# A change to a kernel

A Trainium2 kernel in raw Bass. Each change is traced through the code before it is run; then its result is given, and at the end why.

## The inputs

From the reference program:

~~~python
D_MODEL = 1024
BATCH = 1
SEQ = 512
DEPTH = 2
DEC_BATCH = 8
DEC_SEQ = 4
PAST_LEN = 2048
PAGE_SIZE = 128
N_MIXERS = 2
N_ATTN_LAYERS = (DEPTH + 1) // 2
N_CONV_LAYERS = DEPTH // 2
HEAD_DIM = 64
N_HEADS = D_MODEL // HEAD_DIM
N_KV_HEADS = 4
GQA_GROUP = N_HEADS // N_KV_HEADS
WINDOW = 128
BLOCK = WINDOW
WIN_BUF = min(WINDOW, PAST_LEN)
CONV_WIDTH = 31
D_CONV = D_MODEL
N_GROUPS = 4
EXPERTS_PER_GROUP = 8
N_EXPERTS = N_GROUPS * EXPERTS_PER_GROUP
TOP_K_IN_GROUP = 2
D_EXPERT = D_MODEL // 4
EPS = 1e-6
NEG_INF = -1e30
kernel_name = 'hybrid_swa_sink_conformer_hmoe_step'
_drawn_inputs = setup_inputs
def setup_inputs(seed: int = 0) -> dict:
    key = jax.random.key(seed)
    ks = jax.random.split(key, 32)
    f32 = jnp.float32
    def nrm(k, shape, scale):
        return jax.random.normal(k, shape, f32) * scale
    qkv_out = (N_HEADS + 2 * N_KV_HEADS) * HEAD_DIM
    return {
        'x_prompt': nrm(ks[0], (BATCH, SEQ, D_MODEL), 1.0),
        'x_sample': nrm(ks[1], (DEC_BATCH, DEC_SEQ, D_MODEL), 1.0),
        'cache_k': nrm(ks[2], (N_ATTN_LAYERS, DEC_BATCH, WIN_BUF, N_KV_HEADS, HEAD_DIM), 1.0),
        'cache_v': nrm(ks[3], (N_ATTN_LAYERS, DEC_BATCH, WIN_BUF, N_KV_HEADS, HEAD_DIM), 1.0),
        'state_conv': nrm(ks[4], (N_CONV_LAYERS, DEC_BATCH, CONV_WIDTH - 1, D_CONV), 1.0),
        'w_qkv': nrm(ks[5], (N_ATTN_LAYERS, D_MODEL, qkv_out), D_MODEL ** -0.5),
        'w_o': nrm(ks[6], (N_ATTN_LAYERS, N_HEADS * HEAD_DIM, D_MODEL), (N_HEADS * HEAD_DIM) ** -0.5),
        'attn_sinks': nrm(ks[7], (N_ATTN_LAYERS, N_HEADS), 0.5),
        'w_pw1': nrm(ks[8], (N_CONV_LAYERS, D_MODEL, 2 * D_CONV), D_MODEL ** -0.5),
        'b_pw1': nrm(ks[9], (N_CONV_LAYERS, 2 * D_CONV), 0.02),
        'w_dw': nrm(ks[10], (N_CONV_LAYERS, CONV_WIDTH, D_CONV), CONV_WIDTH ** -0.5),
        'b_dw': nrm(ks[11], (N_CONV_LAYERS, D_CONV), 0.02),
        'conv_ln_g': 1.0 + nrm(ks[12], (N_CONV_LAYERS, D_CONV), 0.02),
        'conv_ln_b': nrm(ks[13], (N_CONV_LAYERS, D_CONV), 0.02),
        'w_pw2': nrm(ks[14], (N_CONV_LAYERS, D_CONV, D_MODEL), D_CONV ** -0.5),
        'b_pw2': nrm(ks[15], (N_CONV_LAYERS, D_MODEL), 0.02),
        'norm_mix_g': 1.0 + nrm(ks[16], (DEPTH, D_MODEL), 0.02),
        'norm_ffn_g': 1.0 + nrm(ks[17], (DEPTH, D_MODEL), 0.02),
        'w_group_router': nrm(ks[18], (DEPTH, D_MODEL, N_GROUPS), D_MODEL ** -0.5),
        'b_group_router': nrm(ks[19], (DEPTH, N_GROUPS), 0.01),
        'w_expert_router': nrm(ks[20], (DEPTH, D_MODEL, N_EXPERTS), D_MODEL ** -0.5),
        'b_expert_router': nrm(ks[21], (DEPTH, N_EXPERTS), 0.01),
        'w_gate': nrm(ks[22], (DEPTH, N_EXPERTS, D_MODEL, D_EXPERT), D_MODEL ** -0.5),
        'w_up': nrm(ks[23], (DEPTH, N_EXPERTS, D_MODEL, D_EXPERT), D_MODEL ** -0.5),
        'w_down': nrm(ks[24], (DEPTH, N_EXPERTS, D_EXPERT, D_MODEL), D_EXPERT ** -0.5),
        'final_norm_g': 1.0 + nrm(ks[25], (D_MODEL,), 0.02),
    }
def setup_inputs(seed=0):
    import zlib
    import numpy as np
    out = dict(_drawn_inputs(seed))
    spreads = {}
    factors = {}
    for name, (base, spread) in spreads.items():
        noise = np.random.default_rng([zlib.crc32(name.encode()), seed]).standard_normal(out[name].shape)
        drawn = base * np.exp(spread * noise) if base else spread * noise
        out[name] = jnp.asarray(drawn.astype(out[name].dtype))
    for name, factor in factors.items():
        out[name] = (out[name] * factor).astype(out[name].dtype)
    return out
~~~

## The kernel

This version passes the check below. Parts that the changes do not touch are left out, as marked.

~~~python
from contextlib import ExitStack
import numpy as np
import concourse.bass as bass
from concourse import mybir
from concourse.alu_op_type import AluOpType as ALU
F32 = mybir.dt.float32
F32R = mybir.dt.float32r
I32 = mybir.dt.int32
U32 = mybir.dt.uint32
ACT = mybir.ActivationFunctionType
AX_X = mybir.AxisListType.X
ds = bass.ds
P = 128
D = 1024
KT = D // P
NP, NB, NQ = 512, 8, 4
NS = NB * NQ
T = NP + NS
TH = T // 2
NT = 5
H, HKV, DH = 16, 4, 64
G4 = H // HKV
WIN = 128
CW = 31
HIST = CW - 1
SEG = HIST + NQ
UW = HIST + NP + NB * SEG
# ... lines 28 to 40 left out
V_MIX, V_FFN, V_BA, V_BG, V_BDW, V_LNG, V_LNB, V_BPW2, V_DW = 0, 2, 4, 5, 6, 7, 8, 9, 10
NV = V_DW + CW
PE_TAPS = 3
ACT_TAPS = 8
END_TAPS = 10
assert ACT_TAPS % 4 == 0
def rows_of(t):
    return P if t < 4 else NS
class Steps:
    def __init__(self, eng, sem, start=0):
        self.eng, self.sem, self.start, self.n = eng, sem, start, 0
# ... lines 52 to 61 left out
def after(eng, sem, n):
    if not (isinstance(n, int) and n <= 0):
        eng.wait_ge(sem, n)
def settle(eng, sem):
    eng.sem_inc(sem, 1)
def hybrid_step(nc, x_prompt, x_sample, cache_k, cache_v, state_conv, w_qkv, w_o, attn_sinks,
# ... lines 68 to 72 left out
    def sb(name, shape, dt=F32):
        return ctx.enter_context(nc.sbuf_tensor(name, shape, dt))
    in_use = []
    def sem(name):
        in_use.append(nc.alloc_semaphore(name))
        return in_use[-1]
# ... lines 79 to 82 left out
    with ctx:
        ps = ctx.enter_context(nc.psum_tensor("ps", [P, 8, 512], F32))
        x_T = sb("x_T", [P, KT, T])
        at = {}
# ... lines 87 to 92 left out
        areaA = sb("areaA", [P, KT * T])
        at["B"] = nc.sbuf_base
        areaB = sb("areaB", [P, KT * UW])
# ... lines 96 to 99 left out
        ident = sb("ident", [P, P])
        ones = sb("ones", [P, P])
        before = sb("before", [P, P])
        slot_no = sb("slot_no", [P, CAP])
        chan = sb("chan", [P, KT, NV])
# ... lines 105 to 115 left out
        def halves(name, shape, area, first=0):
# ... lines 117 to 123 left out
        eps_col = small[:, 0:1]
# ... lines 125 to 130 left out
        NK = WIN + NS
# ... lines 132 to 135 left out
        half = lambda a: a.rearrange("p (c t) -> p c t", c=2)
# ... lines 137 to 146 left out
        def first_columns(sp, name, w, at):
            columns_landed[name] = [nc.alloc_semaphore(f"{name}_weights_landed{s}") for s in range(2)]
            for s in range(2):
                sp.dma_start(wring[:, s], columns(w, at[s])).then_inc(columns_landed[name][s], 16)
# ... lines 151 to 158 left out
        def load_down(sp, l, e, s):
            sp.dma_start(ring_down(s), rows_by_partition(w_down, l, e)).then_inc(down_landed[l][s], 16)
# ... lines 161 to 167 stand in the diff
            o_high = halves("o_high", [P, KT, T], "ring", 13888)
            o_low = halves("o_low", [P, KT, T], "S")
            w = w_halves_A
            junk = scratch[:, 12352:13376]
            sq = areaB[:, 0:2 * T].rearrange("p (b t) -> p b t", b=2)
# ... lines 173 to 186 left out
            s_probs = h_flat[:, NB * NK:2 * NB * NK].rearrange("p (b s) -> p b s", b=NB)
            s_p_T = h_flat[:, 2560:3584].rearrange("p (b r) -> p b r", b=NB)
# ... lines 189 to 199 left out
                                axis=1).astype(np.float32)
            pick_dram = nc.inline_tensor(pick, "head_pick").ap()
# ... lines 202 to 207 stand in the diff
            w_high = [sem(f"mix_w_high{s}") for s in range(2)]
            w_ready = [sem(f"mix_w_ready{s}") for s in range(2)]
# ... lines 210 to 212 left out
            squared, rooted, inverted, diag_ready = sem("mix_squared"), sem("mix_rooted"), sem("mix_inverted"), sem("mix_diag_ready")
# ... lines 214 to 219 left out
            scored, top_step, topped, exped = sem("scored"), sem("top_step"), sem("topped"), sem("exped")
            sunk, sunk_exped, totalled, norm_step, normed = sem("sunk"), sem("sunk_exped"), sem("totalled"), sem("norm_step"), sem("normed")
            inv_step = sem("inv_step")
            probs_turned, probs_kept, mixed = sem("probs_turned"), sem("probs_kept"), sem("mixed")
            o_high_done, o_ready = sem("o_high_done"), sem("o_ready")
            s_scored, s_step, s_shifted, s_exped = sem("sample_scored"), sem("sample_step"), sem("sample_shifted"), sem("sample_exped")
            s_turned, s_new_turned, s_kept, s_new_kept = sem("sample_turned"), sem("sample_new_turned"), sem("sample_kept"), sem("sample_new_kept")
            s_mixed, s_normed = sem("sample_mixed"), sem("sample_normed")
            s_o_turned, s_o_kept, s_o_high, s_o_ready = sem("sample_o_turned"), sem("sample_o_kept"), sem("sample_o_high"), sem("sample_o_ready")
            added = [sem(f"w_o_added{s}") for s in range(2)]
# ... lines 230 to 233 left out
            score_bank = lambda a, n: ps[:, 2 + a, (n % 2) * 256:(n % 2 + 1) * 256]
            turned_bank = lambda n: ps[:, 4 + n % 2, :].rearrange("p (a c q) -> p a c q", a=2, c=2)
# ... lines 236 to 242 stand in the diff
            landed_by = lambda i: 32 * min(i // 2 + 1, 5) + 64 * max(i // 2 - 4, 0)
            def load_weights(sp, i):
# ... lines 245 to 249 left out
                elif i < Q0:
                    src = columns(w_qkv[0], 1024 + i * P)
                    for a in range(2):
                        sp.dma_start(wring[:, s, 4 * a:4 * a + 4], src[:, 4 * a:4 * a + 4]).then_inc(w_landed[s], 16)
# ... lines 254 to 258 left out
            with nc.Block() as block:
                @block.sync
                def _(sp):
                    for t in range(NT):
                        src = x_prompt2[t * P:(t + 1) * P, :] if t < 4 else x_sample2
                        sp.dma_start(x_in[0:rows_of(t), t, :], src).then_inc(x_landed[t], 16)
# ... lines 265 to 276 left out
                    for new, old in ((k_sample, cache_k), (v_sample, cache_v)):
                        sp.dma_start(new[0, :, 0:WIN - NQ].rearrange("b s g d -> b s (g d)"),
                                     old[0, :, NQ:WIN].rearrange("b s g d -> b s (g d)")).then_inc(kv_stored, 16)
# ... lines 280 to 352 left out
                    a.wait()
# ... lines 354 to 363 stand in the diff
                        if t >= 3:
                            pe.wait_ge(x_kept, t - 2)
                        for k in range(KT):
                            mm = pe.transpose(ps[:, b + k // 4, (k % 4) * P:(k % 4) * P + r],
                                              x_in[0:r, t, k * P:(k + 1) * P], ident[0:r, 0:r])
                        mm.then_inc(x_turned, 1)
                    TERMS = ((0, x_high), (0, x_low), (1, x_high))
                    def project(i, bank, ks, cs=(0, 1)):
                        s = i % 2
                        for k in ks:
                            for which, x in TERMS:
                                for c in cs:
                                    mm = pe.matmul(ps[:, bank + c, 0:TH], w[:, s, which, k, :], x[:, k, c * TH:(c + 1) * TH],
                                                   start=(k == 0 and which == 0 and x is x_high), stop=(k == KT - 1 and which == 1))
                        return mm
                    pe.wait_ge(x_ready, 3)
# ... lines 380 to 385 stand in the diff
                    pe.wait_ge(w_ready[1], 1)
                    project(1, 0, range(KT)).then_inc(projected[1], 1)
                    pe.wait_ge(diag_ready, NT)
                    pe.wait_ge(vals_kept, 1)
# ... lines 390 to 428 left out
                    def score(j, hf):
# ... lines 430 to 434 left out
                        for n in (2 * hf, 2 * hf + 1):
                            for a in range(2):
                                lo = DH * a
# ... lines 438 to 440 left out
                    def turn(j, n):
                        pe.wait_ge(normed, 4 * j + n + 1)
                        after(pe, probs_kept, 4 * j + n - 1)
                        for a in range(2):
                            for c in halves_of(n):
                                mm = pe.transpose(turned_bank(n)[:, a, c, :], probs[:, j % 2, n, a, c * P:(c + 1) * P], ident[:, :])
                        mm.then_inc(probs_turned, 1)
                    def mix(j, n):
                        pe.wait_ge(probs_kept, 4 * j + n + 1)
                        if n == 0:
                            after(pe, o_ready, j)
                            if j == 0:
                                pe.wait_ge(sink_ready, 5)
                        for c in halves_of(n):
                            for a in range(2):
                                g = 2 * (j // 4) + a
                                mm = pe.matmul(ps[DH * a:DH * a + DH, 6, n * P:(n + 1) * P], v_rows[:, n - 1 + c, g * DH:(g + 1) * DH],
                                               p_T[:, (4 * j + n) % 3, a, c, :], start=(c == halves_of(n)[0]), stop=(c == 1))
                        mm.then_inc(mixed, 1)
                    def sample_scores():
                        pe.wait_ge(q_kept, 8)
                        pe.wait_ge(k_kept, 2)
                        for b in range(NB):
                            for new in range(2):
                                for g in range(HKV):
                                    lo, m = DH * (g % 2), g // 2
                                    q = s_q_new[lo:lo + DH, b].rearrange("p k t -> p (k t)")
                                    keys = k_T[lo:lo + DH, m, NP:T] if new else s_keys_T[lo:lo + DH, b, m, :]
                                    at = slice(WIN, NK) if new else slice(0, WIN)
# ... lines 470 to 481 stand in the diff
                    def sample_mix():
                        pe.wait_ge(s_kept, 1)
                        pe.wait_ge(s_new_kept, 1)
                        pe.wait_ge(vcache_landed, 16)
                        for new in range(2):
                            for b in range(NB):
                                for g in range(HKV):
                                    out = ps[32 * g:32 * g + 32, 7, b * DH:(b + 1) * DH]
                                    rows = s_pn_T[:, b, 32 * g:32 * g + 32] if new else s_p_T[:, b, 32 * g:32 * g + 32]
                                    vals = v_rows[0:NS, 4, g * DH:(g + 1) * DH] if new else s_val_rows[:, b, g * DH:(g + 1) * DH]
                                    mm = pe.matmul(out, rows, vals, start=(new == 0 and b == 0), stop=(new == 1 and b == NB - 1))
                        mm.then_inc(s_mixed, 1)
# ... lines 494 to 500 stand in the diff
                        nxt = Q0 + j + 1
                        score(j, 0)
                        if j >= 2:
                            mix(j - 2, 3)
# ... lines 505 to 513 left out
                        if j >= 1:
                            mix(j - 1, 0)
                            turn(j - 1, 2)
                        if j < 7:
                            project(nxt, 0, range(4, KT)).then_inc(projected[nxt % 2], 1)
                        if j >= 1:
# ... lines 520 to 558 stand in the diff
                        back(n, 1).then_inc(projected[n % 2], 1)
                    for n in range(2, KT):
                        back(n, 0)
                        back(n, 1).then_inc(projected[n % 2], 1)
# ... lines 563 to 565 left out
                @block.scalar
                def _(act):
# ... lines 568 to 574 stand in the diff
                        nc.scalar.activation(x_T[:, :, t * P:t * P + r],
                                             ps[:, b:b + 2, :].rearrange("p b (k t) -> p (b k) t", t=P)[:, :, 0:r],
                                             ACT.Copy).then_inc(x_kept, 1)
                    def x_highs(t):
                        r = rows_of(t)
                        act.wait_ge(x_gain_done, t + 1)
                        nc.scalar.activation(x_high[:, :, t * P:t * P + r], x_gained[:, t % 2, :, 0:r], ACT.Copy).then_inc(x_high_done, 1)
                    def high(i):
# ... lines 583 to 585 left out
                        nc.scalar.activation(w[:, s, 0], wring[:, s], ACT.Copy).then_inc(w_high[s], 1)
# ... lines 587 to 595 left out
                    nc.scalar.activation(v_halves[:, 0], w_v, ACT.Copy).then_inc(v_high, 1)
# ... lines 597 to 602 left out
                    nc.scalar.activation(rstd_cols, ssq, ACT.Sqrt, scale=1.0 / D, bias=eps_col).then_inc(rooted, 1)
                    act.wait_ge(spread, 1)
                    nc.scalar.activation(rstd_row[:, 0:NP], ps[:, 6, :], ACT.Copy).then_inc(rstd_kept, 1)
                    nc.scalar.activation(rstd_row[:, NP:T], ps[:, 7, 0:NS], ACT.Copy).then_inc(rstd_kept, 1)
                    for t in range(NT):
                        r = rows_of(t)
                        act.wait_ge(v_projected, t + 1)
                        nc.scalar.activation(v_rows[0:r, t, :], ps[0:r, 2 + t % 2, 0:256], ACT.Copy,
                                             scale=rstd_cols[0:r, t:t + 1]).then_inc(v_kept, 1)
# ... lines 612 to 615 left out
                    for r in range(4):
                        act.wait_ge(keys_turned, r + 1)
                        nc.scalar.activation(s_keys_T[:, 2 * r:2 * r + 2].rearrange("p b m s -> p (b m s)"), ps[:, 6 + r % 2, :],
                                             ACT.Copy).then_inc(keys_kept, 1)
                    def exps(j, hf):
                        act.wait_ge(topped, 2 * j + hf + 1)
# ... lines 622 to 629 left out
                    def sink_exps(j):
                        act.wait_ge(sunk, j + 1)
                        nc.scalar.activation(gap[:, j % 2], gap[:, j % 2], ACT.Exp, scale=0.125).then_inc(sunk_exped, 1)
                    def keep(j, n):
# ... lines 634 to 637 left out
                        nc.scalar.activation(p_T[:, i % 3, :, c:2, :], turned_bank(n)[:, :, c:2, :], ACT.Copy).then_inc(probs_kept, 1)
                    def keep_out_high(j):
                        act.wait_ge(mixed, 4 * j + 4)
                        nc.scalar.activation(o_high[:, j, 0:NP], ps[:, 6, :], ACT.Copy).then_inc(o_high_done, 1)
# ... lines 642 to 655 left out
                    for b in range(NB):
                        if b == 0:
                            act.wait_ge(s_shifted, 2)
                        nc.scalar.activation(s_probs[:, b, :], s_probs[:, b, :], ACT.Exp, scale=0.125, bias=s_nbias[:, b:b + 1],
                                             accum_out=s_total[:, b:b + 1]).then_inc(s_exped, 1)
                        if b in (2, 4):
                            keep(7, (b - 2) // 2)
# ... lines 663 to 672 stand in the diff
                        if n + 2 < KT:
                            high(O0 + n + 2)
                        act.wait_ge(added[n % 2], n // 2 + 1)
                        if n >= 2:
                            act.wait_ge(summed, n - 1)
# ... lines 678 to 686 stand in the diff
                        after(v, x_ready, t - 1)
                        v.tensor_tensor(x_gained[:, t % 2, :, 0:r], x_T[:, :, t * P:t * P + r],
                                        chan[:, :, V_MIX:V_MIX + 1].to_broadcast([P, KT, r]), ALU.mult).then_inc(x_gain_done, 1)
                    def x_lows(t):
                        r = rows_of(t)
                        v.wait_ge(x_high_done, t + 1)
                        at = slice(t * P, t * P + r)
# ... lines 694 to 700 left out
                    for t in range(1, NT):
                        gain(t)
                        x_lows(t - 1)
                        if t == 3:
# ... lines 705 to 710 stand in the diff
                    v.reciprocal(rstd_cols, rstd_cols).then_inc(inverted, 1)
                    v.wait_ge(inverted, 1)
                    for t in range(NT):
                        r = rows_of(t)
# ... lines 715 to 723 left out
                    def keep_q(j):
# ... lines 725 to 727 left out
                        v.tensor_tensor(half(q_T[:, j % 2, :]), ps[:, 0:2, 0:TH], half(rstd_row[:, :]), ALU.mult).then_inc(norm_step, 1)
                        v.wait_ge(norm_step, j + 1)
                        v.tensor_copy(s_q_new[:, :, j, :], q_T[:, j % 2, NP:T].rearrange("p (b t) -> p b t", b=NB)).then_inc(q_kept, 1)
                    def tops(j, hf):
# ... lines 732 to 745 left out
                        v.tensor_scalar(nbias[:, j % 2, c], top[:, j % 2, c], -0.125, None, ALU.mult).then_inc(topped, 1)
                    def sink_gap(j):
                        v.tensor_tensor(gap[:, j % 2], sinks[:, j, :], top[:, j % 2], ALU.subtract).then_inc(sunk, 1)
                    def normalise(j):
# ... lines 750 to 753 left out
                        v.reciprocal(inv[:, j % 2], total[:, j % 2]).then_inc(inv_step, 1)
# ... lines 755 to 760 left out
                    def keep_out_low(j):
                        v.wait_ge(o_high_done, j + 1)
                        v.tensor_tensor(o_low[:, j, 0:NP], ps[:, 6, :], o_high[:, j, 0:NP].bitcast(F32), ALU.subtract).then_inc(o_ready, 1)
# ... lines 764 to 774 left out
                    v.tensor_copy(ks_out, ps[0:NS, 7, 256:512]).then_inc(k_kept, 1)
# ... lines 776 to 791 left out
                    for b in range(0, NB, 3):
                        n = min(3, NB - b)
                        rows = ps[:, (0, 1, 7)[b // 3], 0:n * NK].rearrange("p (b s) -> p b s", s=NK)
                        s.done(v.tensor_tensor(s_probs[:, b:b + n, :], rows, s_bias[:, b:b + n, :], ALU.add))
                    s.wait()
                    s.link(v.tensor_reduce(s_top, s_probs, AX_X, ALU.max))
# ... lines 798 to 818 stand in the diff
                        v.tensor_copy(s_o[lo:lo + DH, 4 * m:4 * m + 4, :].rearrange("p i (b t) -> p i b t", t=NQ),
                                      rows.rearrange("p b (i t) -> p i b t", i=G4)).then_inc(s_o_kept, 1)
                    v.wait_ge(s_o_high, 1)
# ... lines 822 to 828 stand in the diff
                        if n == 3:
                            v.wait_ge(route_landed[0], 64)
                            v.tensor_tensor(w_route[:, :, :], w_route[:, :, :], chan[:, :, V_FFN:V_FFN + 1].to_broadcast([P, KT, NR]),
                                            ALU.mult).then_inc(route_scaled[0], 1)
        std, rstd = areaS[:, 0:T], areaS[:, T:2 * T]
        def norm_stage(name, prefetch=None):
            sq = areaS[:, 2 * T:4 * T].rearrange("p (b t) -> p b t", b=2)
            squared, used, rooted = sem(name + "_squared"), sem(name + "_used"), sem(name + "_rooted")
            with nc.Block() as block:
# ... lines 838 to 842 left out
                def _(act):
                    for k in range(KT):
                        if k >= 2:
                            act.wait_ge(used, k - 1)
                        nc.scalar.activation(sq[:, k % 2, :], x_T[:, k, :], ACT.Square).then_inc(squared, 1)
                    act.wait_ge(used, KT)
                    nc.scalar.activation(half(std), ps[:, 0:2, 0:TH], ACT.Sqrt, scale=1.0 / D,
                                         bias=eps_col).then_inc(rooted, 1)
                    act.wait_ge(rooted, 1)
# ... lines 852 to 911 left out
        def project_back_stage(name, w, w_halves, operand, norm, offset, l, rows_stored, stores):
            sq = areaB[:, 0:2 * T].rearrange("p (b t) -> p b t", b=2)
# ... lines 914 to 916 left out
            added = [sem(f"{name}_added{s}") for s in range(2)]
            squared, summed = sem(f"{name}_squared"), sem(f"{name}_summed")
            inverted, scaled, out = sem(f"{name}_inverted"), sem(f"{name}_scaled"), sem(f"{name}_operand_ready")
            route_landed[l], route_scaled[l] = sem(f"route_weights_landed{l}"), sem(f"route_weights_scaled{l}")
            with nc.Block() as block:
# ... lines 922 to 940 left out
                def _(pe):
# ... lines 942 to 948 stand in the diff
                        cols.multiply(pe, s, 0, first=s == 0)
                    def turn(n):
                        for s in range(2):
                            pe.wait_ge(added[s], n)
                            cols.multiply(pe, s, n)
                            sums(2 * n + s - 2, s, isinstance(n, int) and n == 1 and s == 0, False)
# ... lines 955 to 960 left out
                def _(v):
                    if norm:
                        v.reciprocal(ln_std, ln_std).then_inc(inverted, 1)
                    if norm:
                        v.wait_ge(inverted, 1)
                    def scale(k):
                        v.tensor_tensor(operand[:, k, :], operand[:, k, :], ln_std, ALU.mult).then_inc(scaled, 1)
                    cols.x_lows(v, operand, scale if norm else None)
                    def add(n, last):
                        for s in range(2):
# ... lines 971 to 974 left out
                            v.scalar_tensor_tensor(xs, ps[:, 2 * s:2 * s + 2, 0:TH], off, xs,
                                                   ALU.add, ALU.add).then_inc(added[s], 1)
# ... lines 977 to 985 left out
                def _(act):
                    cols.high(act, 0, 0)
                    for k in range(KT):
                        if norm:
                            act.wait_ge(scaled, k + 1)
                            nc.scalar.activation(operand[:, k, :], operand[:, k, :], ACT.Silu,
                                                 scale=chan[:, k, V_LNG:V_LNG + 1], bias=chan[:, k, V_LNB:V_LNB + 1]).then_inc(out, 1)
# ... lines 993 to 995 left out
                    def square(n, first, last):
                        for s in range(2):
                            if not last:
                                cols.high(act, s, n + 1)
                            act.wait_ge(added[s], n + 1)
# ... lines 1001 to 1008 left out
        def conv_stage():
# ... lines 1010 to 1017 left out
            inverted, scaled = sem("mix1_inverted"), sem("mix1_scaled")
# ... lines 1019 to 1035 left out
            with nc.Block() as block:
# ... lines 1037 to 1046 left out
                def _(pe):
# ... lines 1048 to 1061 left out
                    def taps(k, b, early, final=False):
# ... lines 1063 to 1070 left out
                        if final:
                            pe.wait_ge(end_diag_ready, END_TAPS)
                            for j in range(END_TAPS):
                                at = CW - END_TAPS + j
# ... lines 1075 to 1231 left out
        def layernorm_stage():
# ... lines 1233 to 1239 left out
            sq = areaS[:, 2048:2048 + 2 * T].rearrange("p (b t) -> p b t", b=2)
            centred, squared, summed = sem("ln_centred"), sem("ln_squared"), sem("ln_summed")
            rooted = sem("ln_rooted")
            with nc.Block() as block:
# ... lines 1244 to 1274 left out
                def _(act):
                    for k in range(KT):
# ... lines 1277 to 1279 left out
                        nc.scalar.activation(sq[:, k % 2, :], c_T[:, k, :], ACT.Square).then_inc(squared, 1)
                    act.wait_ge(summed, KT)
                    nc.scalar.activation(half(ln_std), ps[:, 2:4, 0:TH], ACT.Sqrt, scale=1.0 / D, bias=eps_col).then_inc(rooted, 1)
                    act.wait_ge(rooted, 1)
# ... lines 1284 to 1302 left out
        final_gain, final_gain_landed = areaC[:, 3 * D:4 * D], nc.alloc_semaphore("final_gain_landed")
# ... lines 1304 to 1326 left out
        def table_matmuls(pe, match_ready, j, table_made, bank):
            for c in range(2 * NT):
                pe.wait_ge(match_ready, 2 * NT * j + c + 1)
                for a in range(2):
                    mm = pe.matmul(table(bank)[a * CAP:(a + 1) * CAP, :], match[:, c, :], tagged[c // NT][:, c % NT, :],
# ... lines 1332 to 1338 stand in the diff
            h_out = areaB[:, 2048:2048 + 3 * D].rearrange("p (b n) -> p b n", b=3)
            logits_T = areaB[:, 5120:5120 + T - 256]
            rooted, logits_T_done, logits_T_kept = sem(f"rooted{l}"), sem(f"logits_T_done{l}"), sem(f"logits_T_kept{l}")
            logits_done, turned = sem(f"logits_done{l}"), sem(f"x_turned{l}")
            filled, step, exped = sem(f"route_filled{l}"), sem(f"route_step{l}"), sem(f"route_exped{l}")
            dif_ready, choice_ready, ranked = sem(f"route_dif_ready{l}"), sem(f"choice_ready{l}"), sem(f"ranked{l}")
# ... lines 1345 to 1351 stand in the diff
                @block.sync
# ... lines 1353 to 1372 left out
                def _(pe):
                    pe.wait_ge(route_scaled[l], 1)
                    for k in range(KT):
                        for c in range(2):
# ... lines 1377 to 1391 stand in the diff
                            mm = pe.transpose(ps[0:r, b + k // 4, (k % 4) * P:(k % 4 + 1) * P],
                                              h_T[:, k, t * P:t * P + r], ident[:, :])
                        mm.then_inc(turned, 1)
                    pe.wait_ge(logits_T_kept, 2)
                    for t in range(NT):
                        r, lo, at = rows_of(t), 64 * (t // 2 > 0), (t - 2 * (t // 2 > 0)) * P
# ... lines 1398 to 1404 left out
                    for u in range(NT):
                        mm = pe.matmul(ps[:, 3, (u + 1) * NE:(NT + 1) * NE].rearrange("p (t e) -> p t e", e=NE), ones[:, :],
                                       taken[:, u:u + 1, :].to_broadcast([P, NT - u, NE]), start=False, stop=(u == NT - 1))
                    mm.then_inc(ranked, 1)
# ... lines 1409 to 1415 stand in the diff
                        if t >= 3:
                            act.wait_ge(h_stored[t % 3], 16)
                        by_part = ps[0:r, b:b + 2, :].rearrange("p c n -> p (c n)").rearrange("t (p k) -> t k p", k=KT)
                        nc.scalar.activation(h_out[0:r, t % 3, :].rearrange("t (k p) -> t k p", k=KT), by_part,
                                             ACT.Copy, scale=rstd[0:r, t:t + 1]).then_inc(h_scaled, 1)
# ... lines 1421 to 1427 stand in the diff
                    nc.scalar.activation(g_exp, g_exp, ACT.Exp).then_inc(exped, 1)
# ... lines 1429 to 1431 left out
                def _(v):
# ... lines 1433 to 1435 left out
                    for k in range(KT):
# ... lines 1437 to 1445 stand in the diff
                        r = rows_of(t)
                        s.done(v.scalar_tensor_tensor(logits[0:r, t, :], route_rows(t)[0:r, :], rstd[0:r, t:t + 1], b_rows[0:r, :],
# ... lines 1448 to 1632 left out
                    def turn(x):
                        pe.wait_ge(gathered[x.s], 16 * x.q + 16)
                        after(pe, turned_kept, x.e - 1)
                        turn_rows(pe, x.s, x.odd).then_inc(turned, 1)
# ... lines 1637 to 1834 left out
                        def mix(t):
                            r = rows_of(t)
                            v.wait_ge(first_scaled, t + 1)
                            v.scalar_tensor_tensor(x_rows[0:r, t, :], pairs[0:r, t, 1, :], weight[0:r, NT + t:NT + t + 1],
                                                   x_rows[0:r, t, :], ALU.mult, ALU.add).then_inc(mixed, 1)
# ... lines 1840 to 1949 left out
    for i, shape in enumerate(_OUTS):
# ... lines 1951 to 1954 left out
~~~

## The check

Each version is built for the chip and then run in the instruction-level simulator with its race detector on. The run must end, and the outputs must be finite and agree with the reference within bounds. A version can fail by a data race, a semaphore race, a deadlock, NaN or inf, wrong values, a read of memory that it has not written, or a refusal by the build. The simulator fills memory that was never written with NaN and refuses most reads of bytes that still belong to an earlier tile.

## Change 1, to the kernel above

~~~diff
--- before.py
+++ after.py
@@ -161,7 +161,7 @@
         w_q = w_qkv[0][:, 0:1024].rearrange("(k p) (m a i c) -> m a i p k c", p=P, m=2, a=2, i=G4)
         def attention_stage():
             x_in = areaS[:, :].rearrange("p (t d) -> p t d", t=NT)
-            vals = areaA[0:NV, 0:D]
+            vals = areaB[0:NV, 0:D]
             x_high = halves("mix_x_high", [P, KT, T], "h_T")
             x_low = halves("mix_x_low", [P, KT, T], "C")
             v_halves = halves("v_halves", [P, 2, KT, 256], "ring", 8256)
@@ -202,6 +202,7 @@
             row_dram = nc.inline_tensor(row_vals, "row_values").ap()
             x_landed = [sem(f"x_landed{t}") for t in range(NT)]
             vals_landed, const_step, vals_turned, vals_kept = sem("vals_landed"), sem("const_step"), sem("vals_turned"), sem("vals_kept")
+            gain_landed, gain_turned, gain_kept = sem("gain_landed"), sem("gain_turned"), sem("gain_kept")
             x_turned, x_kept, x_gain_done = sem("x_turned"), sem("x_kept"), sem("x_gain_done")
             x_high_done, x_ready = sem("x_high_done"), sem("x_ready")
             w_landed = [sem(f"mix_w_landed{s}") for s in range(2)]
@@ -236,7 +237,7 @@
             keys_from = lambda n: P if n == 0 else 0
             halves_of = lambda n: (1,) if n == 0 else (0, 1)
             col = lambda a, n: 4 * (n // 2) + 2 * a + n % 2
-            out_banks = lambda n: 4 * (n % 2)
+            out_banks = lambda n: slice(2 + n % 2, 5 + n % 2, 2)
             s_scores = lambda b: ps[:, (0, 1, 7)[b // 3], (b % 3) * NK:(b % 3 + 1) * NK]
             Q0, O0, NW = 2, 10, 18
             w_back = w_o[0].rearrange("(m a i c) n -> m a c i n", m=2, a=2, i=G4)
@@ -354,10 +355,10 @@
                 @block.tensor
                 def _(pe):
                     pe.wait_ge(const_step, 9)
-                    pe.wait_ge(vals_landed, 8 * 16)
+                    pe.wait_ge(gain_landed, 16)
                     for k in range(KT):
-                        mm = pe.transpose(ps[:, 7, k * NV:(k + 1) * NV], vals[:, k * P:(k + 1) * P], ident[0:NV, 0:NV])
-                    mm.then_inc(vals_turned, 1)
+                        mm = pe.transpose(ps[:, 7, 2 * k:2 * k + 2], vals[0:2, k * P:(k + 1) * P], ident[0:2, 0:2])
+                    mm.then_inc(gain_turned, 1)
                     for t in range(NT):
                         r, b = rows_of(t), 2 * (t % 3)
                         pe.wait_ge(x_landed[t], 16)
@@ -380,6 +381,11 @@
                     pe.wait_ge(x_kept, 3)
                     pe.wait_ge(w_ready[0], 1)
                     project(0, 4, range(KT), (0,))
+                    pe.wait_ge(vals_landed, 7 * 16)
+                    pe.wait_ge(gain_kept, 1)
+                    for k in range(KT):
+                        mm = pe.transpose(ps[:, 7, k * NV:(k + 1) * NV], vals[:, k * P:(k + 1) * P], ident[0:NV, 0:NV])
+                    mm.then_inc(vals_turned, 1)
                     pe.wait_ge(x_ready, NT)
                     pe.wait_ge(x_kept, NT)
                     project(0, 4, range(KT), (1,)).then_inc(projected[0], 1)
@@ -470,12 +476,13 @@
                                     mm = pe.matmul(s_scores(b)[32 * g:32 * g + 32, at], q, keys, start=True, stop=True)
                         mm.then_inc(s_scored, 1)
                     def sample_turn():
-                        pe.wait_ge(topped, 16)
-                        pe.wait_ge(probs_kept, 32)
+                        pe.wait_ge(s_shifted, 1)
                         for b in range(NB):
                             pe.wait_ge(s_exped, b + 1)
-                            mm = pe.transpose(ps[:, 2 + b // 4, (b % 4) * P:(b % 4 + 1) * P], s_probs[:, b, 0:WIN], ident[:, :])
+                            mm = pe.transpose(ps[:, b // 4, (b % 4) * P:(b % 4 + 1) * P], s_probs[:, b, 0:WIN], ident[:, :])
                         mm.then_inc(s_turned, 1)
+                    def sample_new_turn():
+                        pe.wait_ge(probs_kept, 32)
                         for b in range(NB):
                             mm = pe.transpose(ps[0:NS, 4 + b // 4, (b % 4) * P:(b % 4 + 1) * P], s_probs[:, b, WIN:NK], ident[:, :])
                         mm.then_inc(s_new_turned, 1)
@@ -494,7 +501,7 @@
                     def sample_out_turn():
                         pe.wait_ge(s_normed, 2)
                         for b in range(NB):
-                            mm = pe.transpose(ps[:, 2 + b // 4, (b % 4) * P:(b % 4 + 1) * P],
+                            mm = pe.transpose(ps[:, b // 4, (b % 4) * P:(b % 4 + 1) * P],
                                               o_twice[:, b].rearrange("p a d -> p (a d)"), ident[:, :])
                         mm.then_inc(s_o_turned, 1)
                     for j in range(8):
@@ -520,39 +527,44 @@
                             mix(j - 1, 1)
                             turn(j - 1, 3)
                             mix(j - 1, 2)
-                    mix(6, 3)
-                    turn(7, 0)
-                    turn(7, 1)
-                    mix(7, 0)
-                    turn(7, 2)
-                    mix(7, 1)
-                    turn(7, 3)
-                    mix(7, 2)
-                    mix(7, 3)
                     OUT = ((0, o_high), (0, o_low), (1, o_high))
-                    def back(n, c):
+                    def back(n, c, ks=range(KT)):
                         s = n % 2
-                        if c == 0:
+                        if c == 0 and ks[0] == 0:
                             pe.wait_ge(w_ready[s], (O0 + n) // 2 + 1)
                             after(pe, added[s], n // 2)
-                        for k in range(KT):
-                            if n == 0 and c == 0:
+                        for k in ks:
+                            if n < 2 and c == 0:
                                 pe.wait_ge(o_ready, k + 1)
                             for which, o in OUT:
-                                mm = pe.matmul(ps[:, out_banks(n) + c, 0:TH], w[:, s, which, k, :], o[:, k, c * TH:(c + 1) * TH],
+                                mm = pe.matmul(ps[:, 2 + n % 2 + 2 * c, 0:TH], w[:, s, which, k, :], o[:, k, c * TH:(c + 1) * TH],
                                                start=(k == 0 and which == 0 and o is o_high), stop=(k == KT - 1 and which == 1))
                         return mm
                     def sums(k, first, last):
                         pe.wait_ge(x_squared, k + 1)
                         for c in range(2):
-                            mm = pe.matmul(ps[:, 6 + c, 0:TH], ones[:, :], sq[:, k % 2, c * TH:(c + 1) * TH],
+                            mm = pe.matmul(ps[64 * c:64 * c + 64, 6, 0:(256, T - 256)[c]], ones[:, 0:64], sq[:, k % 2, (0, 256)[c]:(256, T)[c]],
                                            start=first, stop=last)
                         mm.then_inc(summed, 1)
+                    mix(6, 3)
+                    pe.wait_ge(topped, 16)
+                    back(0, 0, range(0, 6))
+                    back(1, 0, range(0, 6))
+                    turn(7, 0)
+                    turn(7, 1)
+                    back(0, 0, (6,))
+                    mix(7, 0)
+                    turn(7, 2)
+                    back(1, 0, (6,))
+                    mix(7, 1)
+                    turn(7, 3)
                     sample_turn()
-                    pe.wait_ge(s_shifted, 1)
-                    back(0, 0)
+                    mix(7, 2)
+                    sample_new_turn()
+                    mix(7, 3)
+                    back(0, 0, (7,))
                     sample_mix()
-                    back(1, 0)
+                    back(1, 0, (7,))
                     sample_out_turn()
                     pe.wait_ge(s_o_ready, 1)
                     for n in range(2):
@@ -568,7 +580,7 @@
                     rows = [(V_MIX, norm_mix_g), (V_FFN, norm_ffn_g), (V_BA, b_pw1.rearrange("l (a n) -> (l a) n", a=2)),
                             (V_BDW, b_dw), (V_LNG, conv_ln_g), (V_LNB, conv_ln_b), (V_BPW2, b_pw2), (V_DW, w_dw[0])]
                     for at, src in rows:
-                        act.dma_start(vals[at:at + src.shape[0], :], src).then_inc(vals_landed, 16)
+                        act.dma_start(vals[at:at + src.shape[0], :], src).then_inc(gain_landed if at == V_MIX else vals_landed, 16)
                     def take(t):
                         r, b = rows_of(t), 2 * (t % 3)
                         act.wait_ge(x_turned, t + 1)
@@ -663,10 +675,10 @@
                     nc.scalar.activation(s_gap, s_gap, ACT.Exp, scale=0.125).then_inc(s_exped, 1)
                     keep(7, 2)
                     keep(7, 3)
+                    act.wait_ge(s_turned, 1)
+                    nc.scalar.activation(s_p_T.rearrange("p b r -> p (b r)"), ps[:, 0:2, :].rearrange("p c n -> p (c n)"),
+                                         ACT.Copy).then_inc(s_kept, 1)
                     keep_out_high(7)
-                    act.wait_ge(s_turned, 1)
-                    nc.scalar.activation(s_p_T.rearrange("p b r -> p (b r)"), ps[:, 2:4, :].rearrange("p c n -> p (c n)"),
-                                         ACT.Copy).then_inc(s_kept, 1)
                     act.wait_ge(s_o_kept, HKV)
                     nc.scalar.activation(o_high[:, :, NP:T], s_o, ACT.Copy).then_inc(s_o_high, 1)
                     for n in range(KT):
@@ -678,9 +690,9 @@
                         nc.scalar.activation(sq[:, n % 2, :], x_T[:, n, :], ACT.Square).then_inc(x_squared, 1)
                 @block.vector
                 def _(v):
-                    v.wait_ge(vals_turned, 1)
-                    v.tensor_copy(chan[:, :, :].rearrange("p k n -> p (k n)"), ps[:, 7, 0:KT * NV]).then_inc(vals_kept, 1)
-                    v.wait_ge(vals_kept, 1)
+                    v.wait_ge(gain_turned, 1)
+                    v.tensor_copy(chan[:, :, 0:2], ps[:, 7, 0:2 * KT].rearrange("p (k n) -> p k n", n=2)).then_inc(gain_kept, 1)
+                    v.wait_ge(gain_kept, 1)
                     def gain(t):
                         r = rows_of(t)
                         v.wait_ge(x_kept, t + 1)
@@ -705,6 +717,8 @@
                             low(0)
                     x_lows(NT - 1)
                     low(1)
+                    v.wait_ge(vals_turned, 1)
+                    v.tensor_copy(chan[:, :, 2:NV], ps[:, 7, 0:KT * NV].rearrange("p (k n) -> p k n", n=NV)[:, :, 2:NV]).then_inc(vals_kept, 1)
                     v.wait_ge(v_high, 1)
                     v.tensor_tensor(v_halves[:, 1], w_v, v_halves[:, 0].bitcast(F32), ALU.subtract).then_inc(v_ready, 1)
                     v.wait_ge(rooted, 1)
@@ -798,21 +812,21 @@
                     s.link(v.tensor_scalar(s_top, s_top, s_sink8, None, ALU.max))
                     v.tensor_scalar(s_nbias, s_top, -0.125, None, ALU.mult).then_inc(s_shifted, 1)
                     v.tensor_scalar(s_gap, s_top, -1.0, s_sink8, ALU.mult, ALU.add).then_inc(s_shifted, 1)
+                    keep_out_low(6)
                     normalise(7)
-                    keep_out_low(6)
                     v.wait_ge(s_exped, NB + 1)
                     s.link(v.tensor_tensor(s_total, s_total, s_gap, ALU.add))
                     s.link(v.reciprocal(s_inv, s_total))
-                    keep_out_low(7)
                     v.wait_ge(s_new_turned, 1)
                     v.tensor_copy(s_pn_T.rearrange("p b r -> p (b r)"),
                                   ps[0:NS, 4:6, :].rearrange("p c n -> p (c n)")).then_inc(s_new_kept, 1)
+                    keep_out_low(7)
                     v.wait_ge(s_mixed, 1)
                     for a in range(2):
                         v.tensor_tensor(o_twice[:, :, a, :], ps[:, 7, :].rearrange("p (b d) -> p b d", d=DH),
                                         s_inv.unsqueeze(2).to_broadcast([P, NB, DH]), ALU.mult).then_inc(s_normed, 1)
                     v.wait_ge(s_o_turned, 1)
-                    spread_out = ps[:, 2:4, :].rearrange("p c (b r) -> p (c b) r", r=P)
+                    spread_out = ps[:, 0:2, :].rearrange("p c (b r) -> p (c b) r", r=P)
                     for g in range(HKV):
                         lo, m = DH * (g % 2), g // 2
                         rows = spread_out[lo:lo + DH, :, 32 * g + 16 * m:32 * g + 16 * m + 16]
@@ -822,7 +836,7 @@
                     v.tensor_tensor(o_low[:, :, NP:T], s_o, o_high[:, :, NP:T].bitcast(F32), ALU.subtract).then_inc(s_o_ready, 1)
                     for n in range(KT):
                         v.wait_ge(projected[n % 2], (O0 + n) // 2 + 1)
-                        v.tensor_tensor(half(x_T[:, n, :]), ps[:, out_banks(n):out_banks(n) + 2, 0:TH], half(x_T[:, n, :]),
+                        v.tensor_tensor(half(x_T[:, n, :]), ps[:, out_banks(n), 0:TH], half(x_T[:, n, :]),
                                         ALU.add).then_inc(added[n % 2], 1)
                         if n + 2 < KT:
                             low(O0 + n + 2)
@@ -942,7 +956,7 @@
                     def sums(k, s, first, last):
                         pe.wait_ge(squared, k + 1)
                         for c in range(2):
-                            mm = pe.matmul(ps[:, 6 + c, 0:TH], ones[:, :], sq[:, s, c * TH:(c + 1) * TH],
+                            mm = pe.matmul(ps[64 * c:64 * c + 64, 6, 0:(256, T - 256)[c]], ones[:, 0:64], sq[:, s, (0, 256)[c]:(256, T)[c]],
                                            start=first, stop=last)
                         mm.then_inc(summed, 1)
                     for s in range(2):
@@ -1332,7 +1346,7 @@
                                    start=(c == 0), stop=(c == 2 * NT - 1))
             mm.then_inc(table_made, 1)
         def route_stage(l):
-            std = areaB[:, 0:T]
+            std = areaB[:, 0:T - 256]
             rstd = small[:, 124:124 + NT]
             std_turned, inverted, gained = sem(f"std_turned{l}"), sem(f"rstd_ready{l}"), sem(f"x_gained{l}")
             h_scaled = sem(f"h_rows_scaled{l}")
@@ -1345,7 +1359,7 @@
             match_ready, table_made = sem(f"match_ready{l}"), sem(f"table_made{l}")
             h_stored = [sem(f"h_rows_stored{l}{b}") for b in range(3)]
             h_banks = (4, 6, 0)
-            std_cols = ps[:, 1, 300:300 + NT]
+            std_cols = lambda t: ps[:, 1, 300 + t:301 + t] if t < 2 else ps[:, 3, 440 + t - 2:441 + t - 2]
             route_rows = lambda t: ps[:, 2, t * NR:(t + 1) * NR] if t < 2 else ps[:, 3, 320 + (t - 2) * NR:320 + (t - 1) * NR]
             rank_cols, count_cols = ps[:, 3, 0:NT * NE], ps[:, 3, NT * NE:(NT + 1) * NE]
             with nc.Block() as block:
@@ -1377,15 +1391,15 @@
                             mm = pe.matmul(ps[64 * c:64 * c + NR, 0, 0:(256, T - 256)[c]], w_route[:, k, :],
                                            x_T[:, k, (0, 256)[c]:(256, T)[c]], start=(k == 0), stop=(k == KT - 1))
                     mm.then_inc(logits_T_done, 1)
-                    pe.wait_ge(rooted, 1)
+                    pe.wait_ge(rooted, 2)
                     for t in range(NT):
-                        r = rows_of(t)
-                        mm = pe.matmul(std_cols[0:r, t:t + 1], std[0:1, t * P:t * P + r], ones[0:1, 0:1], start=True, stop=True)
+                        r, lo, at = rows_of(t), 64 * (t // 2 > 0), (t - 2 * (t // 2 > 0)) * P
+                        mm = pe.matmul(std_cols(t)[0:r, :], std[lo:lo + 1, at:at + r], ones[lo:lo + 1, 0:1], start=True, stop=True)
                     mm.then_inc(std_turned, 1)
                     def turn(t):
                         r, b = rows_of(t), h_banks[t % 3]
                         if t == 2:
-                            pe.wait_ge(inverted, 2)
+                            pe.wait_ge(inverted, 3)
                         if t >= 3:
                             pe.wait_ge(h_scaled, t - 2)
                         for k in range(KT):
@@ -1409,7 +1423,9 @@
                     table_matmuls(pe, match_ready, 0, table_made, 3)
                 @block.scalar
                 def _(act):
-                    nc.scalar.activation(half(std), ps[:, 6:8, 0:TH], ACT.Sqrt, scale=1.0 / D, bias=eps_col).then_inc(rooted, 1)
+                    for lo, n in ((0, 256), (64, T - 256)):
+                        nc.scalar.activation(std[lo:lo + 1, 0:n], ps[lo:lo + 1, 6, 0:n], ACT.Sqrt, scale=1.0 / D,
+                                             bias=eps_col[lo:lo + 1]).then_inc(rooted, 1)
                     def keep(t):
                         r, b = rows_of(t), h_banks[t % 3]
                         act.wait_ge(turned, t + 1)
@@ -1421,7 +1437,7 @@
                     act.wait_ge(logits_T_done, 1)
                     nc.scalar.activation(logits_T[0:NR, 0:256], ps[0:NR, 0, 0:256], ACT.Copy).then_inc(logits_T_kept, 1)
                     nc.scalar.activation(logits_T[64:64 + NR, :], ps[64:64 + NR, 0, 0:T - 256], ACT.Copy).then_inc(logits_T_kept, 1)
-                    act.wait_ge(inverted, 2)
+                    act.wait_ge(inverted, 3)
                     for t in range(4):
                         keep(t)
                     act.wait_ge(dif_ready, 1)
@@ -1437,9 +1453,10 @@
                         v.tensor_scalar(h_T[:, k, :], x_T[:, k, :], chan[:, k, V_FFN + l:V_FFN + l + 1], None,
                                         ALU.mult).then_inc(gained, 1)
                     v.wait_ge(std_turned, 1)
-                    v.reciprocal(rstd[:, 0:4], std_cols[:, 0:4]).then_inc(inverted, 1)
-                    v.reciprocal(rstd[0:NS, 4:5], std_cols[0:NS, 4:5]).then_inc(inverted, 1)
-                    v.wait_ge(inverted, 2)
+                    v.reciprocal(rstd[:, 0:2], ps[:, 1, 300:302]).then_inc(inverted, 1)
+                    v.reciprocal(rstd[:, 2:4], ps[:, 3, 440:442]).then_inc(inverted, 1)
+                    v.reciprocal(rstd[0:NS, 4:5], std_cols(4)[0:NS, :]).then_inc(inverted, 1)
+                    v.wait_ge(inverted, 3)
                     v.wait_ge(logits_done, 1)
                     v.wait_ge(filled, 4)
                     for t in range(NT):
~~~

### Trace

1. The hunks, in order.
- `vals` moves from areaA to `areaB[0:NV, 0:D]`, which overlaps `sq = areaB[:, 0:2 * T]`.
- New semaphores `gain_landed`, `gain_turned`, `gain_kept`.
- `out_banks(n)` becomes banks (2,4) for even n and (3,5) for odd n.
- PE first transposes only `vals[0:2]` into bank 7 columns 0:16; the full transpose moves behind `project(0, 4, ..., (0,))`.
- `sample_turn` writes banks 0,1, waits `s_shifted` 1 and drops `topped` 16 and `probs_kept` 32; `sample_new_turn` takes `probs_kept` 32. `sample_out_turn` writes banks 0,1.
- `back` gains `ks` and bank `2 + n % 2 + 2 * c`; `sums` writes bank 6, partitions 64c; the tail is reordered.
- The V_MIX DMA increments `gain_landed`.
- ACT copies `s_p_T` from banks 0:2 ahead of `keep_out_high(7)`.
- DVE copies `chan` in two parts, reorders `keep_out_low`, reads banks 0:2 and `out_banks(n)`.
- `project_back_stage.sums` takes the bank 6 layout.
- `route_stage`: `std` is 288 wide, `std_cols` lies in banks 1 and 3, `rooted` counts 2, `inverted` counts 3.

2. Counts. `rows` has 8 entries: one gives `gain_landed` 16, seven give `vals_landed` 112 = `7 * 16`. `gain_turned`, `gain_kept`, `vals_turned` and `vals_kept` each get one increment. `rooted` gets 2 and `inverted` 3, matching the waits.

3. Bank 7 early. The small transposes read `vals[0:2]`, the two rows of `norm_mix_g`, after `gain_landed`. DVE reads columns 0:16 and increments `gain_kept`; the full transpose (8 × 41 = 328 columns) waits `gain_kept` 1 and `vals_landed` 112. Is there a cycle? DVE waits `vals_turned` after `low(1)`. PE reaches that transpose needing `x_ready` 3, `x_kept` 3 and `w_ready[0]` 1, all raised earlier. The x transposes use b = 0, 2, 4, 0, 2, hence banks 0 to 5. Later writes to bank 7 follow `pe.wait_ge(vals_kept, 1)`. `gain(t)` reads `chan[:, :, 0:1]`, written by the first copy and guarded by `v.wait_ge(gain_kept, 1)`.

4. `vals` against `sq`. ACT writes `sq` after `added`, which follows `projected` from `back`; DVE has long since waited `vals_turned`. Other views of areaB in this stage are in lines left out.

5. Early `back` groups. `back(0, 0, range(0, 6))` writes bank 2 and `back(1, 0, ...)` bank 3, the score banks, after `pe.wait_ge(topped, 16)`, the wait that guarded these banks for the old `sample_turn`. The bodies of `tops` and `exps` are left out. `o_ready` 6 comes from `keep_out_low(5)`, placed in lines left out. `o_ready` 7 comes from `keep_out_low(6)`, which needs `o_high_done` 7, hence `mixed` 28, raised by `mix(6, 3)` before. `turn(7, 0)` needs `normed` 29 from `normalise(7)`, now behind `keep_out_low(6)`; the position of `keep_out_high(6)` on ACT is left out. Groups in banks 2 and 3 stay open, and no `start=True` lands there: `turn` and `sample_new_turn` use 4,5, `mix` 6, `sample_turn` 0,1, `sample_mix` 7.

6. ACT against PE in the tail. ACT order: exps b=0..2, `keep(7, 0)`, b=3,4, `keep(7, 1)`, b=5..7, gap, `keep(7, 2)`, `keep(7, 3)`, the `s_p_T` copy, `keep_out_high(7)`. PE: `turn(7, 2)` needs `probs_kept` 29, `mix(7, 1)` 30, `sample_turn` needs `s_exped` 8, which needs only `keep(7, 1)` and so `turn(7, 1)`. `sample_new_turn` needs `probs_kept` 32, which needs `turn(7, 3)`, already issued. `back(0, 0, (7,))` needs `o_ready` 8: DVE needs `s_new_turned` and `o_high_done` 8, both produced ahead of it. No wait is circular.

7. Banks 0,1,7. `s_shifted` 1 follows the DVE reads of the sample scores through the `s.wait()` chain, so `sample_turn` may overwrite 0,1. `sample_out_turn` waits `s_normed` 2, which follows `s_mixed`, which follows `s_kept`: the ACT read of 0:2 is finished. Banks 4,5: `back(n, 1)` follows `sample_mix`, which waited `s_new_kept`. For n=2, `back(2, 0)` waits `added[0]` 1, freeing banks 2 and 4; n=7 waits `added[1]` 3. The DVE slice `slice(3, 6, 2)` gives banks 3,5, as `back` writes them. `sums` in bank 6 waits `x_squared`, downstream of `o_ready` 8.

8. `sums` shapes. c=0: out 64 × 256, `sq` columns 0:256. c=1: partitions 64:128, 288 columns, `sq` 256:544. The Trainium skill, "PSUM — Partial Sum Buffer", states that groups in different quadrants of one bank are independent, so both `start=first` flags stand. These are column tiles on one row tile.

9. Route Sqrt and `std` matmuls. Partition 0 holds tokens 0:256, partition 64 tokens 256:544. t=0,1: lo 0, at 0 and 128, bank 1 columns 300, 301. t=2,3,4: lo 64, at 0, 128, 256, bank 3 columns 440 to 442; t=4 reads 256:288, inside 288. The two row tiles write different banks among themselves. With NR = 36 (4 + 32; its line is left out), `route_rows(4)` ends at 320 + 108 = 428, below 440. `eps_col[64:65]` starts on the input's partition.

10. Bank 1 after `std`. `turn(2)` writes banks 0,1 and waits `inverted` 3, covering the read of columns 300:302.

11. Bank 3: do the new DVE reads meet a PE write? DVE reads `ps[:, 3, 440:442]` and `std_cols(4)` after `std_turned`. PE writes bank 3 next in the loop after `logits_T_kept` 2 (`route_rows(t)`, t ≥ 2), then `rank_cols`. The same skill page says two engines on one bank and quadrant collide even at disjoint columns, so these writes need order. The route writes come after the `turn` definition; if `turn(2)` is called before them, its `inverted` 3 wait orders them. The calls of `turn` are not printed. Between `mm.then_inc(turned, 1)` and `pe.wait_ge(logits_T_kept, 2)` the listing is continuous, so no `turn` call stands there: the calls lie in the left-out lines 1398 to 1404, after the head of the `route_rows` loop.

12. Following that through. PE order: `std` matmuls, `std_turned`, wait `logits_T_kept` 2, loop over t. ACT raises `logits_T_kept` after `logits_T_done` only, before its own `inverted` wait. So at the loop head PE has no order against the reciprocals. In the old code the reciprocals read bank 1 and this loop wrote banks 2,3, so none was needed. Now DVE's second and third reciprocals read bank 3, behind eight `h_T` gains, while t=2,3,4 write bank 3 columns 320:428. The printed lines show no wait on `inverted` before them; the loop body is left out, yet the diff changes every old `inverted, 2` wait and shows only three: in `turn`, on ACT, on DVE. Unless `turn(2)` is called inside the loop before its t=2 write, the accesses are unordered. DVE waits `logits_done` after `inverted` 3, which orders nothing for PE.

13. Row tiles in bank 3. The `std` matmuls with lo 64 and the route writes for t ≥ 2 also use lo 64, one row tile.

14. Weighing. Counts agree, no cycle is found, the attention tail closes on printed waits. The open item is step 12: PE writes of `route_rows(2..4)` in bank 3 against the DVE reciprocals reading columns 440:443 of the same bank on shared quadrants. The bytes are disjoint, so values would agree; the fault is a bank conflict between unordered engines. The forecast is a data race in the first `route_stage`, with a pass as the alternative if `turn(2)` precedes those writes.

Verdict before the run: it fails with a data race (chance of passing: 42 in 100).

### Result

The version failed with a data race.

~~~text
PsumBankConflict: PSUM bank conflict (core 0): PE WRITE(ps) and the earlier DVE READ(ps) both use PSUM bank 3, partitions 0-31, and nothing orders them: the earlier instruction is DVE instruction #339 and engine PE is only synchronized with DVE instructions through #328.
Prior Instruction I-2985 : DVE Reciprocal out=[dt.float32@small_set+128:[[160, 32], [1, 1]]] in=[dt.float32@ps_set+1978:[[4096, 32], [1, 1]]]  update:S[rstd_ready0]++1
Current Instruction I-2865 :  PE Matmult out=[dt.float32@ps_set+1856:[[4096, 128], [1, 36]]] in=[dt.float32@ident_set+8256:[[128, 36], [1, 36]], dt.float32@areaB_set+421888:[[6512, 36], [1, 128]]] start_tensor_calc=True stop_tensor_calc=True is_transpose=True tile_size=(64, 128) tile_position=(64, 0) 
~~~

## Trying a fix

Step 12 found this: PE instruction I-2865 starts at 1856 = 3 * 512 + 320, `route_rows(2)`. DVE's I-2985 reads 1978, bank 3 column 442, in the third reciprocal. Before its t = 2 write, PE must wait for `inverted` 3, covering both bank 3 reads.

~~~diff
--- before.py
+++ after.py
@@ -1410,4 +1410,6 @@
                     for t in range(NT):
                         r, lo, at = rows_of(t), 64 * (t // 2 > 0), (t - 2 * (t // 2 > 0)) * P
+                        if t == 2:
+                            pe.wait_ge(inverted, 3)
                         mm = pe.transpose(route_rows(t)[0:r, :], logits_T[lo:lo + NR, at:at + r], ident[lo:lo + NR, lo:lo + NR])
                     mm.then_inc(logits_done, 1)
~~~

The wait orders every bank 3 write of the loop after both reciprocals there. DVE raises `inverted` 3 after `std_turned`, already issued by PE, and before `logits_done`, so the printed order has no cycle. The count stays 3 in both calls. Left-out lines ahead of the `h_T` gains could still hide a dependence, and a later conflict or wrong value could surface, but both look unlikely. Chance of passing: 87 in 100.

The patched version passed the check.

The run confirms that waiting for `inverted` 3 at t = 2 closes the reported conflict, and the check found no later fault behind it; the patched version was not run on a chip. It cures the fault and keeps the whole change. The route writes for t = 2 to 4 now come after the gains and the reciprocals. The same wait in `turn(2)`, later on PE, is now redundant.

## Why change 1 failed

The deciding rule comes from the Trainium skill, "PSUM — Partial Sum Buffer": two engines on one bank and quadrant collide even at disjoint columns. Before the change the reciprocals read bank 1, which `route_rows` never writes, and `turn(2)` waited on `inverted` before writing it. The change moved the second and third reciprocals' reads to bank 3 and left PE with no wait on `inverted` ahead of `route_rows(2)`.

By that page, when the two overlap in time on a chip, it raises `PSUM_COLLISION`, the run ends with status 1004, and the colliding reads mostly return wrong data (not run).

The trace in hindsight. The forecast before the first run was right. Steps 11 and 12 decided it.

Step 14 is false in "The bytes are disjoint, so values would agree": the page cited in step 11 states that colliding readers mostly get wrong data, and that disjoint columns collide too.

Step 12 rested on the unprinted calls of `turn`; the message settles that `turn(2)` did not precede the t = 2 write. Step 9 guessed NR = 36, which the message's `[1, 36]` confirms. Steps 4 and 5 leaned on left-out lines. The trace named no second fault, and the patched version showed none.

To carry over. When a PSUM result moves into a bank already in use, list every access by a different engine to that bank and quadrant that could overlap the result's write or one of its reads, and find what orders each pair. A wait that guarded the old bank helps in the new one only if it also orders the accesses there.
